# A change to a kernel

A Trainium2 kernel in raw Bass. Each change is traced through the code before it is run; then its result is given, and at the end why.

## The inputs

From the reference program:

~~~python
D_MODEL = 1024
BATCH = 1
SEQ = 2048
DEPTH = 1
N_META = 16
CONV_WIDTH = 512
CONV_K = 31
N_HEADS = 8
HEAD_DIM = 64
ATTN_WIDTH = N_HEADS * HEAD_DIM
Q_BLOCK = 128
N_GROUPS = 8
EXPERTS_PER_GROUP = 8
N_EXPERTS = N_GROUPS * EXPERTS_PER_GROUP
TOP_K = 2
D_EXPERT = 256
ROW_BLOCK = 256
RMS_EPS = 1e-6
LN_EPS = 1e-5
IN_SPLITS = (2 * CONV_WIDTH, ATTN_WIDTH, ATTN_WIDTH, ATTN_WIDTH, N_HEADS, D_MODEL, D_MODEL)
IN_COLS = sum(IN_SPLITS)
kernel_name = "hybrid_conformer_fox_hmoe_block"
_drawn_inputs = setup_inputs
def setup_inputs(seed: int = 0) -> dict:
    key = jax.random.key(seed)
    ks = jax.random.split(key, 24)
    f32 = jnp.float32
    nrm = lambda k, shape, scale: jax.random.normal(k, shape, f32) * scale
    return {
        "x": nrm(ks[0], (BATCH, SEQ, D_MODEL), 1.0),
        "meta": nrm(ks[1], (N_META, D_MODEL), 1.0),
        "norm1_g": 1.0 + nrm(ks[2], (DEPTH, D_MODEL), 0.02),
        "w_in": nrm(ks[3], (DEPTH, D_MODEL, IN_COLS), D_MODEL ** -0.5),
        "b_in": nrm(ks[4], (DEPTH, IN_COLS), 0.02),
        "dw_w": nrm(ks[5], (DEPTH, CONV_K, CONV_WIDTH), CONV_K ** -0.5),
        "dw_b": nrm(ks[6], (DEPTH, CONV_WIDTH), 0.02),
        "conv_ln_g": 1.0 + nrm(ks[7], (DEPTH, CONV_WIDTH), 0.02),
        "conv_ln_b": nrm(ks[8], (DEPTH, CONV_WIDTH), 0.02),
        "w_conv_out": nrm(ks[9], (DEPTH, CONV_WIDTH, D_MODEL), CONV_WIDTH ** -0.5),
        "b_conv_out": nrm(ks[10], (DEPTH, D_MODEL), 0.02),
        "q_norm_g": 1.0 + nrm(ks[11], (DEPTH, HEAD_DIM), 0.02),
        "k_norm_g": 1.0 + nrm(ks[12], (DEPTH, HEAD_DIM), 0.02),
        "b_forget": jax.random.uniform(ks[13], (DEPTH, N_HEADS), f32, 1.0, 3.0),
        "w_attn_out": nrm(ks[14], (DEPTH, ATTN_WIDTH, D_MODEL), ATTN_WIDTH ** -0.5),
        "w_out": nrm(ks[15], (DEPTH, D_MODEL, D_MODEL), D_MODEL ** -0.5),
        "norm2_g": 1.0 + nrm(ks[16], (DEPTH, D_MODEL), 0.02),
        "w_group": nrm(ks[17], (DEPTH, D_MODEL, N_GROUPS), D_MODEL ** -0.5),
        "b_group": nrm(ks[18], (DEPTH, N_GROUPS), 0.01),
        "w_router": nrm(ks[19], (DEPTH, D_MODEL, N_EXPERTS), D_MODEL ** -0.5),
        "b_router": nrm(ks[20], (DEPTH, N_EXPERTS), 0.01),
        "w_gate": nrm(ks[21], (DEPTH, N_EXPERTS, D_MODEL, D_EXPERT), D_MODEL ** -0.5),
        "w_up": nrm(ks[22], (DEPTH, N_EXPERTS, D_MODEL, D_EXPERT), D_MODEL ** -0.5),
        "w_down": nrm(ks[23], (DEPTH, N_EXPERTS, D_EXPERT, D_MODEL), D_EXPERT ** -0.5),
    }
def setup_inputs(seed=0):
    import zlib
    import numpy as np
    out = dict(_drawn_inputs(seed))
    spreads = {}
    factors = {'norm1_g': 3.673,
     'b_in': 2.807,
     'conv_ln_g': 3.786,
     'conv_ln_b': 4.315,
     'b_conv_out': 3.013,
     'q_norm_g': 6.257,
     'k_norm_g': 5.761,
     'norm2_g': 2.751,
     'b_group': 4.077,
     'b_router': 6.298}
    for name, (base, spread) in spreads.items():
        noise = np.random.default_rng([zlib.crc32(name.encode()), seed]).standard_normal(out[name].shape)
        drawn = base * np.exp(spread * noise) if base else spread * noise
        out[name] = __import__('jax').numpy.asarray(drawn.astype(out[name].dtype))
    for name, factor in factors.items():
        out[name] = (out[name] * factor).astype(out[name].dtype)
    return out
~~~

## The kernel

This version passes the check below. Parts that the changes do not touch are left out, as marked.

~~~python
from contextlib import ExitStack
import concourse.bass as bass
import concourse.mybir as mybir
from concourse.alu_op_type import AluOpType as ALU
F32 = mybir.dt.float32
F32R = mybir.dt.float32r
BF16 = mybir.dt.bfloat16
I32 = mybir.dt.int32
U32 = mybir.dt.uint32
ACT = mybir.ActivationFunctionType
AX = mybir.AxisListType
P = 128
D = 1024
DC = D // P
SEQ = 2048
META = 16
L = META + SEQ
NT = SEQ // P
# ... lines 19 to 22 left out
HD = 64
PAIRS = HEADS // 2
GROUPS = 8
PER_GROUP = 8
EXPERTS = GROUPS * PER_GROUP
# ... lines 28 to 44 left out
    def wait(eng, semaphore, value):
        eng.wait_ge(semaphore, value)
        if not isinstance(value, int):
            key = str(eng.engine).split(".")[-1]
            if key not in passed:
                passed[key] = sem(f"waits_passed_{key}")
            eng.sem_inc(passed[key], 1)
# ... lines 52 to 54 left out
def pair_matmuls(pe, out, lhs, rhs, first, last):
    pe.matmul(out, lhs[0], rhs[0], start=first, stop=False)
    pe.matmul(out, lhs[0], rhs[1], start=False, stop=False)
    return pe.matmul(out, lhs[1], rhs[0], start=False, stop=last)
# ... lines 59 to 73 left out
        rows = slice(h * HD, (h + 1) * HD)
# ... lines 75 to 83 left out
def stage_project(nc, x, meta, norm1_g, w_in, b_in, dw_w, dw_b, q_norm_g, k_norm_g, b_forget,
                  conv_d, gate_d, qk_d, v_d, decay_d, first_head):
    with ExitStack() as ctx:
        def sb(name, shape, dt=F32):
            return ctx.enter_context(nc.sbuf_tensor("project_" + name, shape, dt))
        def sem(name):
            return nc.alloc_semaphore("project_" + name)
        wait = register_waits(sem)
# ... lines 92 to 110 left out
        bank = ctx.enter_context(nc.psum_tensor("project_bank", [P, 8, 512], F32))
        consts_zero = sem("consts_zero")
        consts_ready = sem("consts_ready")
# ... lines 114 to 159 left out
        N_FRONT, N_QK, N_V, N_REST = PER_CT * (CT - 1) + 2 + LAST_GATES, 2 * PAIRS, PAIRS, 2 * DC - FRONT_GATES
# ... lines 161 to 247 left out
        def _(pool):
# ... lines 249 to 261 left out
            pool.dma_start(bias[:, 20:36], b_in[COL_G:].rearrange("(t p) -> p t", p=P),
                         allow_slow_non_contiguous=True).then_inc(param_loaded, 16)
            for half in range(2):
                for j, g in enumerate((q_norm_g, k_norm_g)):
                    pool.dma_start(gain_raw[half * HD:(half + 1) * HD, j:j + 1],
                                 g.rearrange("(p o) -> p o", o=1),
                         allow_slow_non_contiguous=True).then_inc(param_loaded, 16)
            pool.dma_start(conv_bias[:, :], dw_b.rearrange("(t p) -> p t", p=P),
                         allow_slow_non_contiguous=True).then_inc(param_loaded, 16)
            pool.dma_start(f_bias[:, 0:1], b_in[COL_F:COL_G].rearrange("(p o) -> p o", o=1),
                         allow_slow_non_contiguous=True).then_inc(param_loaded, 16)
            pool.dma_start(f_bias[:, 1:2], b_forget.rearrange("(p o) -> p o", o=1),
                         allow_slow_non_contiguous=True).then_inc(param_loaded, 16)
            wait(pool, taps_zeroed, 1)
            for t in range(CT):
                pool.dma_start(taps[:, t, 1:TAP_SLOTS],
                             dw_w[:, t * P:(t + 1) * P].rearrange("k p -> p k"),
                         allow_slow_non_contiguous=True).then_inc(param_loaded, 16)
# ... lines 280 to 302 left out
        def _(pe):
# ... lines 304 to 333 left out
            BESIDE = {8: (0, range(0, 3)), 9: (0, range(3, 6)), 10: (0, range(6, 8)),
                      11: (1, range(0, 3)), 12: (1, range(3, 6)), 13: (1, range(6, 8)),
                      14: (2, range(0, 4)), 15: (2, range(4, 8))}
            for t in range(8, NT):
# ... lines 338 to 340 left out
                i, rows = BESIDE[t]
# ... lines 342 to 356 left out
            def pair_tile(it, b):
# ... lines 358 to 364 left out
                first = isinstance(it, int) and it == 0 and b == 0
# ... lines 366 to 387 left out
        def _(act):
# ... lines 389 to 447 left out
            def pair_tile(it, b):
# ... lines 449 to 459 left out
                first = isinstance(it, int) and it * 2 + b == 0
                last = isinstance(it, int) and it * 2 + b == N_QK - 1
# ... lines 462 to 657 left out
def stage_attend(nc, first_head, v_d, o_d, inv_d):
    with ExitStack() as ctx:
        def sb(name, shape, dt=F32):
            return ctx.enter_context(nc.sbuf_tensor("attend_" + name, shape, dt))
        def sem(name):
            return ctx.enter_context(nc.semaphore("attend_" + name))
        wait = register_waits(sem)
        ORDER = [i for j in range(NT // 2) for i in (NT - 1 - j, j)]
        UNITS = 2 * NT
        TILE = [ORDER[u % NT] for u in range(UNITS)]
        N_GROUP = [-(-(i + 2) // 4) for i in TILE]
# ... lines 669 to 693 left out
        t_bank = ctx.enter_context(nc.psum_tensor("attend_t_bank", [P, 3, 512], F32))
        o_bank = ctx.enter_context(nc.psum_tensor("attend_o_bank", [P, 2, 512], F32))
        consts_ready = sem("consts_ready")
# ... lines 697 to 701 left out
        turned = sem("turned")
# ... lines 703 to 780 left out
        def _(pe):
# ... lines 782 to 798 left out
            def turn(it, u, g):
# ... lines 800 to 807 left out
            def times_values(it, u, g):
# ... lines 809 to 815 left out
                last = TILE[u] + 1
# ... lines 817 to 843 left out
        def _(act):
# ... lines 845 to 847 left out
            def exponentials(it, u):
                last = N_GROUP[u] - 1
# ... lines 850 to 860 left out
            def high(it, u, g):
# ... lines 862 to 928 left out
def stage_merge(nc, conv_ln_g, conv_ln_b, w_conv_out, b_conv_out, w_attn_out,
                conv_d, gate_d, o_d, inv_d, merged_d):
    W_CHUNKS = 2 * CT
    with ExitStack() as ctx:
        def sb(name, shape, dt=F32):
            return ctx.enter_context(nc.sbuf_tensor("merge_" + name, shape, dt))
        def sem(name):
            return ctx.enter_context(nc.semaphore("merge_" + name))
        wait = register_waits(sem)
# ... lines 938 to 959 left out
        consts_ready = sem("consts_ready")
# ... lines 961 to 963 left out
        w_ready = sem("w_ready")
# ... lines 965 to 983 left out
        def over_chunks(eng, prepare, product):
            with eng.Fori(0, TC - 1) as c:
                for t in range(DC):
                    product(c, t)
                    prepare(c + 1, t)
            for t in range(DC):
                product(TC - 1, t)
# ... lines 991 to 1008 left out
        def _(sp):
# ... lines 1010 to 1012 left out
            def load_heads(c):
                wait(sp, o_step, c * 8 + 8)
                cols = bass.ds(c * 512, 512)
                for h in range(2):
                    part = slice(h * HD, (h + 1) * HD)
                    sp.dma_start(o_top[part, :, :], o_d[h, c, 0:HD]).then_inc(o_loaded, 16)
                    sp.dma_start(o_low[part, :, :], o_d[h, c, HD:P]).then_inc(o_loaded, 16)
                    rows = inv_d.rearrange("(o t h) n -> h o t n", h=2, o=1)[h][:, :, cols]
# ... lines 1021 to 1031 left out
            for k in range(W_CHUNKS):
# ... lines 1033 to 1038 left out
                if k == 0:
                    for j, g in enumerate((conv_ln_g, conv_ln_b)):
                        sp.dma_start(ln[:, j, :], g.rearrange("(t p) -> p t", p=P),
                                     allow_slow_non_contiguous=True).then_inc(param_loaded, 16)
                    sp.dma_start(b_out[:, :], b_conv_out.rearrange("(t p) -> p t", p=P),
                                 allow_slow_non_contiguous=True).then_inc(param_loaded, 16)
# ... lines 1045 to 1048 left out
            def chunk(c, next_chunks):
                for t in range(DC):
                    store(c, t)
                    if t % 2 and t // 2 + 2 < DC // 2:
                        load_gates(c, t // 2 + 2)
                    elif t % 2 and next_chunks >= 1:
                        load_gates(c + 1, t // 2 + 2 - DC // 2)
                    if t == 5 and next_chunks == 2:
                        load_conv(c + 2)
                if next_chunks == 2:
                    load_heads(c + 2)
# ... lines 1060 to 1077 left out
        def _(pe):
# ... lines 1079 to 1092 left out
            def product(c, t):
# ... lines 1094 to 1096 left out
                for k in range(2):
# ... lines 1098 to 1101 left out
                    for i in range(CT):
                        r = k * CT + i
                        cols = slice(t * P, (t + 1) * P)
# ... lines 1105 to 1111 left out
        def _(act):
            for s in m_stored:
                act.sem_inc(s, 16)
            def high(k):
# ... lines 1116 to 1206 left out
MORE_JOBS = 32
def expert_of(n):
    return n % GROUPS * PER_GROUP + n // GROUPS
def stage_route(nc, x, norm2_g, w_out, w_group, b_group, w_router, b_router,
                merged_d, out, hn_d, table_d, jobs_d, first_weights):
    CHUNK = 4
    NC = NT // CHUNK
    R = GROUPS + EXPERTS
    with ExitStack() as ctx:
        def sb(name, shape, dt=F32):
            return ctx.enter_context(nc.sbuf_tensor("route_" + name, shape, dt))
        def sem(name):
            return ctx.enter_context(nc.semaphore("route_" + name))
        wait = register_waits(sem)
# ... lines 1221 to 1225 left out
        r_hi = sb("r_hi", [P, DC, R], F32R)
        r_lo = sb("r_lo", [P, DC, R], F32R)
# ... lines 1228 to 1235 left out
        hnT_hi = sb("hnT_hi", [P, DC, CHUNK * P], F32R)
        hnT_lo = sb("hnT_lo", [P, DC, CHUNK * P], F32R)
# ... lines 1238 to 1246 left out
        place = sb("place", [P, CHUNK, EXPERTS])
# ... lines 1248 to 1259 left out
        job = sb("job", [MORE_JOBS, 4], I32)
        job_count = sb("job_count", [1, 1], I32)
        ident = sb("ident", [P, P])
        earlier = sb("earlier", [P, P], BF16)
# ... lines 1264 to 1266 left out
        index64_tiled = sb("index64_tiled", [P, CHUNK * EXPERTS])
        empty = first_weights.down[:, 0, :, :].rearrange("p c n -> p (c n)")[:, 0:2 * SEQ * EXPERTS // P].bitcast(I32)
        h_bank = ctx.enter_context(nc.psum_tensor("route_h_bank", [P, 2, 2, 512], F32))
        t_bank = ctx.enter_context(nc.psum_tensor("route_t_bank", [P, 2, 512], F32))
        r_bank = ctx.enter_context(nc.psum_tensor("route_r_bank", [P, 512], F32))
        s_bank = ctx.enter_context(nc.psum_tensor("route_s_bank", [P, 512], F32))
        consts_ready = sem("consts_ready")
# ... lines 1274 to 1278 left out
        w_ready = sem("w_ready")
# ... lines 1280 to 1292 left out
        hn_lo_ready = sem("hn_lo_ready")
        stored = [sem("stored0"), sem("stored1")]
        logits_done = sem("logits_done")
# ... lines 1296 to 1300 left out
        rank_done = sem("rank_done")
        slots_ready = sem("slots_ready")
# ... lines 1303 to 1307 left out
        slot_step = sem("slot_step")
        tiled = sem("tiled")
        final_step = sem("final_step")
        final_stored = sem("final_stored")
        STEPS, EXP_STEP = 32, 21
        block = ctx.enter_context(nc.Block())
# ... lines 1314 to 1334 stand in the diff
        @block.sync
        def _(sp):
            def load_tile(n, b):
                wait(sp, h_ready, n + 1)
                sp.dma_start(raw(m_lo[:, b, :, :]), merged_d[n]).then_inc(m_loaded[b], 16)
                sp.dma_start(x_sb[:, b, :], x_tiles[n]).then_inc(x_loaded[b], 16)
            for k in range(DC):
                if k == 1:
                    load_tile(0, 0)
                if k >= 4:
                    wait(sp, w_ready, k - 3)
                sp.dma_start(w_raw[:, k % 4, :], w_out[k * P:(k + 1) * P, :]).then_inc(w_loaded[k % 4], 16)
            sp.dma_start(r_raw[:, :, 0:GROUPS], w_group.rearrange("(c p) n -> p c n", p=P)).then_inc(r_loaded, 16)
            sp.dma_start(r_raw[:, :, GROUPS:R], w_router.rearrange("(c p) n -> p c n", p=P)).then_inc(r_loaded, 16)
            sp.dma_start(r_bias[0:GROUPS, :], b_group.rearrange("(p o) -> p o", o=1),
                         allow_slow_non_contiguous=True).then_inc(param_loaded, 16)
            sp.dma_start(r_bias[GROUPS:R, :], b_router.rearrange("(p o) -> p o", o=1),
                         allow_slow_non_contiguous=True).then_inc(param_loaded, 16)
            sp.dma_start(gain[:, :], norm2_g.rearrange("(o d) -> o d", o=1).to_broadcast([P, D]))\
              .then_inc(param_loaded, 16)
# ... lines 1355 to 1363 stand in the diff
                first_weights.load_gate_up(sp, e, expert_of(e))
                first_weights.load_down(sp, e, expert_of(e))
# ... lines 1366 to 1368 left out
        def _(pool):
            def chain(m, n):
                m.then_inc(consts_ready, 1)
                wait(pool, consts_ready, n)
            chain(nc.gpsimd.memset(ident[:, :], 0.0), 1)
            chain(nc.gpsimd.affine_select(out=ident[:, :], in_=ident[:, :], compare_op=ALU.not_equal, fill=1.0,
# ... lines 1375 to 1380 left out
            chain(nc.gpsimd.iota(index64[:, :].rearrange("p (g j) -> p g j", j=PER_GROUP),
                                 [[1, GROUPS], [GROUPS, PER_GROUP]], base=0, channel_multiplier=0,
                                 allow_small_or_imprecise_dtypes=True), 6)
            chain(nc.gpsimd.iota(entry[:, :, :], [[0, 2], [P, NT]], base=0, channel_multiplier=1), 7)
            chain(nc.gpsimd.memset(seen[:, :], 0.0), 8)
            chain(nc.gpsimd.memset(empty, EMPTY), 9)
            chain(nc.gpsimd.iota(starts[:, :], [[P, NT - 1]], base=P, channel_multiplier=0,
                                 allow_small_or_imprecise_dtypes=True), 10)
            chain(nc.gpsimd.iota(lane[:, :], [[1, 1]], base=0, channel_multiplier=1,
                                 allow_small_or_imprecise_dtypes=True), 11)
# ... lines 1391 to 1406 stand in the diff
            pe.wait_ge(consts_ready, 11)
# ... lines 1408 to 1416 stand in the diff
                n = c * CHUNK + j
                b = j % 2
                first = isinstance(c, int) and j == 0
                pe.wait_ge(m_lo_ready, n + 1)
                pe.wait_ge(h_ready, n + 1)
                for half in range(2):
                    cols = slice(512 * half, 512 * (half + 1))
                    for i in range(DC):
                        if first and half == 0:
                            pe.wait_ge(w_ready, i + 1)
# ... lines 1427 to 1442 stand in the diff
                        m = nc.tensor.transpose(s_bank[:, j * R:(j + 1) * R], logitT[:, j * P:(j + 1) * P],
                                                ident[0:R, 0:R])
                    m.then_inc(logits_turned, 1)
                elif part == 3 and behind:
                    pe.wait_ge(both_ready, c + 1)
                    for j in range(CHUNK):
                        out = r_bank[:, j * EXPERTS:(j + 1) * EXPERTS]
# ... lines 1450 to 1456 stand in the diff
            pe.wait_ge(final_step, 4)
            nc.tensor.matmul(r_bank[0:MORE_JOBS, 0:EXPERTS], extra16[:, :], earlier[0:EXPERTS, 1:EXPERTS + 1],
                             start=True, stop=True).then_inc(counts_done, 1)
        @block.scalar
        def _(act):
            for s in stored:
                act.sem_inc(s, 32)
            def high_m(c, j):
                n = c * CHUNK + j
                wait(act, m_loaded[j % 2], c * 32 + (16 * (j // 2) + 16))
                nc.scalar.activation(m_hi[:, j % 2, :, :], raw(m_lo[:, j % 2, :, :]), ACT.Copy).then_inc(m_hi_ready, 1)
            for k in range(DC):
                if k == 1:
                    high_m(0, 0)
                wait(act, w_loaded[k % 4], 16 * (k // 4 + 1))
                nc.scalar.activation(w_hi[:, k, :], w_raw[:, k % 4, :], ACT.Copy).then_inc(w_hi_ready, 1)
            wait(act, r_loaded, 32)
            nc.scalar.activation(r_hi[:, :, :], r_raw[:, :, :], ACT.Copy).then_inc(w_hi_ready, 1)
            wait(act, param_loaded, 48)
            def high(c, j):
# ... lines 1477 to 1491 stand in the diff
                wait(act, var_ready, n + 1)
                nc.scalar.activation(stat[:, b, 2:3], stat[:, b, 1:2], ACT.Sqrt).then_inc(root_ready, 1)
                wait(act, hn_ready, n + 1)
                act.dma_start(h_tiles[n], h_sb[:, b, :]).then_inc(stored[b], 16)
                act.dma_start(hn_tiles[n], hn_sb[:, b, :]).then_inc(stored[b], 16)
            def tail(c, part, behind):
                if part == 0 and not behind:
                    high(c, CHUNK - 1)
                elif part == 1 and not behind:
                    wait(act, logits_done, c + 1)
# ... lines 1502 to 1517 stand in the diff
            dve.sem_inc(hn_lo_ready, 1)
            def low_m(c, j):
                wait(dve, m_hi_ready, c * CHUNK + (j + 1))
                nc.vector.tensor_tensor(m_lo[:, j % 2, :, :], raw(m_lo[:, j % 2, :, :]), raw(m_hi[:, j % 2, :, :]),
                                        ALU.subtract).then_inc(m_lo_ready, 1)
            for k in range(DC):
                if k == 1:
                    low_m(0, 0)
                wait(dve, w_hi_ready, k + 1)
                nc.vector.tensor_tensor(w_lo[:, k, :], w_raw[:, k % 4, :], raw(w_hi[:, k, :]), ALU.subtract)\
                  .then_inc(w_ready, 1)
            wait(dve, w_hi_ready, DC + 1)
            nc.vector.tensor_tensor(r_lo[:, :, :], r_raw[:, :, :], raw(r_hi[:, :, :]), ALU.subtract)\
              .then_inc(w_ready, 1)
            wait(dve, param_loaded, 48)
            wait(dve, consts_ready, 11)
            def lower(c, j):
# ... lines 1535 to 1550 stand in the diff
                nc.vector.tensor_tensor(h_sb[:, b, :], h_bank[:, b, :, :].rearrange("p k n -> p (k n)"),
                                        x_sb[:, b, :], ALU.add).then_inc(h_ready, 1)
                wait(dve, squares_summed, n + 1)
                nc.vector.tensor_scalar(s[:, 1:2], s[:, 0:1], 1.0 / D, RMS_EPS, ALU.mult, ALU.add)\
                  .then_inc(var_ready, 1)
                wait(dve, root_ready, n + 1)
                nc.vector.reciprocal(s[:, 3:4], s[:, 2:3]).then_inc(newton_step, 1)
                wait(dve, newton_step, n * 4 + 1)
                nc.vector.scalar_tensor_tensor(out=s[:, 4:5], in0=s[:, 3:4], scalar=s[:, 1:2], in1=s[:, 3:4],
                                               op0=ALU.mult, op1=ALU.mult).then_inc(newton_step, 1)
                wait(dve, newton_step, n * 4 + 2)
                nc.vector.tensor_scalar(s[:, 5:6], s[:, 4:5], -0.5, 1.5, ALU.mult, ALU.add)\
                  .then_inc(newton_step, 1)
                wait(dve, newton_step, n * 4 + 3)
                nc.vector.tensor_tensor(s[:, 6:7], s[:, 5:6], s[:, 3:4], ALU.mult).then_inc(newton_step, 1)
                wait(dve, newton_step, n * 4 + 4)
                nc.vector.scalar_tensor_tensor(out=hn_sb[:, b, :], in0=h_sb[:, b, :], scalar=s[:, 6:7],
                                               in1=gain[:, :], op0=ALU.mult, op1=ALU.mult).then_inc(hn_ready, 1)
# ... lines 1569 to 1572 left out
            def choose(c):
# ... lines 1574 to 1581 left out
                def first_max(values, top, mark):
                    step(v.tensor_reduce(top, values, AX.X, ALU.max))
                    step(v.tensor_tensor(e(9), values, wide(top), ALU.is_equal))
                    step(v.tensor_tensor(e(10), e(9), each_tile(index8[:, :]), ALU.mult))
# ... lines 1586 to 1588 left out
                step(v.tensor_copy(logit[:, :, :], s_bank[:, 0:CHUNK * R].rearrange("p (t n) -> p t n", n=R)))
                groups = logit[:, :, 0:GROUPS]
                experts = logit[:, :, GROUPS:R].rearrange("p t (g j) -> p t g j", j=PER_GROUP)
                first_max(groups, s(0), e(1))
                step(v.tensor_tensor(e(0), groups, wide(s(0)), ALU.subtract))
                p64 = product64[:, :, :]
                step(v.tensor_tensor(p64.rearrange("p t (g j) -> p t g j", j=PER_GROUP), experts,
# ... lines 1596 to 1601 stand in the diff
                first_max(e(4), s(2), e(5))
                step(v.tensor_tensor(s(5), s(2), s(1), ALU.subtract))
                for k in range(2):
# ... lines 1605 to 1609 left out
                    step(v.tensor_tensor(mark, inner, outer, ALU.mult))
                step(v.tensor_tensor(onehot[:, 2, :, :], onehot[:, 0, :, :], onehot[:, 1, :, :], ALU.add))
                for j in range(CHUNK):
                    step(v.tensor_copy(seen16[:, j, :], seen[:, :]))
                    v.tensor_tensor(seen[:, :], seen[:, :], onehot[:, 2, j, :], ALU.add).then_inc(seen_step, 1)
# ... lines 1615 to 1617 left out
                step(v.tensor_reduce(s(3), e(8), AX.X, ALU.add))
                step(v.tensor_scalar(s(4), s(6), 1.0, None, ALU.add))
                step(v.tensor_tensor(s(7), s(3), s(4), ALU.mult))
                step(v.reciprocal(s(8), s(7)))
                cols = bass.ds(c * CHUNK, CHUNK)
                v.tensor_copy(weight[:, 0, cols], s(8)).then_inc(weight_step, 1)
                v.tensor_tensor(weight[:, 1, cols], s(8), s(6), ALU.mult).then_inc(weight_step, 1)
                assert count[0] == STEPS, count[0]
            def find_slots(c):
                v = nc.vector
                wait(dve, rank_done, c + 1)
                v.scalar_tensor_tensor(out=place[:, :, :].rearrange("p t n -> p (t n)"),
                                       in0=r_bank[:, 0:CHUNK * EXPERTS], scalar=float(EXPERTS),
                                       in1=index64_tiled[:, :], op0=ALU.mult, op1=ALU.add).then_inc(slot_step, 1)
                wait(dve, slot_step, c * 5 + 1)
                wait(dve, slots_free, c + 1)
                cols = bass.ds(c * CHUNK, CHUNK)
                v.tensor_copy(entry_now[:, :, :, 0], entry[:, :, cols]).then_inc(slots_ready, 1)
                wait(dve, weight_step, c * 2 + 2)
                v.tensor_copy(entry_now[:, :, :, 1].bitcast(F32), weight[:, :, cols]).then_inc(slots_ready, 1)
                for k in range(2):
                    v.tensor_tensor(product64[:, :, :], place[:, :, :], onehot[:, k, :, :], ALU.mult)\
                     .then_inc(slot_step, 1)
                    wait(dve, slot_step, c * 5 + (2 * k + 2))
                    v.tensor_reduce(slot_f[:, k, :], product64[:, :, :], AX.X, ALU.add).then_inc(slot_step, 1)
                    wait(dve, slot_step, c * 5 + (2 * k + 3))
                    v.tensor_copy(slot[:, k, :], slot_f[:, k, :]).then_inc(slots_ready, 1)
            def tail(c, part, behind):
                if part == 0 and not behind:
                    lower(c, CHUNK - 1)
                elif part == 1 and behind:
                    choose(c)
                elif part == 3 and behind:
                    find_slots(c)
            for j in range(CHUNK):
# ... lines 1653 to 1659 stand in the diff
                wait(dve, final_step, n)
            wait(dve, seen_step, NT)
# ... lines 1662 to 1665 left out
            final(v.tensor_reduce(extra[:, :], exists[:, :], AX.X, ALU.add), 3)
            final(v.tensor_copy(extra16[:, :], extra[:, :].to_broadcast([EXPERTS, MORE_JOBS])), 4)
            wait(dve, counts_done, 2)
            upto = r_bank[0:MORE_JOBS, 0:EXPERTS]
            final(v.tensor_tensor(ended[:, 0, :], upto, lane[:, :].to_broadcast([MORE_JOBS, EXPERTS]), ALU.is_le), 5)
# ... lines 1671 to 1679 left out
            v.scalar_tensor_tensor(out=job[:, 2:3], in0=job_f[:, 0:1], scalar=float(GROUPS), in1=job_f[:, 5:6],
                                   op0=ALU.mult, op1=ALU.add).then_inc(final_step, 1)
            v.tensor_copy(job[:, 1:2], job_f[:, 3:4]).then_inc(final_step, 1)
            v.tensor_copy(job_count[:, :], r_bank[0:1, EXPERTS - 1:EXPERTS]).then_inc(final_step, 1)
# ... lines 1684 to 1697 left out
def stage_experts(nc, weights, hn_d, table_d, jobs_d, out):
# ... lines 1699 to 1701 left out
    with ExitStack() as ctx:
        def sb(name, shape, dt=F32):
            return ctx.enter_context(nc.sbuf_tensor("experts_" + name, shape, dt))
        def sem(name):
            return ctx.enter_context(nc.semaphore("experts_" + name))
        wait = register_waits(sem)
# ... lines 1708 to 1711 left out
        rows = sb("rows", [P, 2, D])
# ... lines 1713 to 1719 left out
        sofar = sb("sofar", [P, 2, D])
        table = sb("table", [P, EXPERTS, 2], I32)
        columns = sb("columns", [P, MORE_JOBS + 2, 2], I32)
        job_sb = sb("job_sb", [1, 2 + 3 * MORE_JOBS], I32)
# ... lines 1724 to 1727 left out
        gu_bank = ctx.enter_context(nc.psum_tensor("experts_gu_bank", [P, 2, 512], F32))
        x_bank = ctx.enter_context(nc.psum_tensor("experts_x_bank", [P, 2, 512], F32))
# ... lines 1730 to 1735 stand in the diff
        columns_loaded = sem("columns_loaded")
        rows_loaded = [sem("rows_loaded0"), sem("rows_loaded1")]
# ... lines 1738 to 1753 left out
        y_free = sem("y_free")
# ... lines 1755 to 1765 left out
        def further_count(eng):
            wait(eng, jobs_loaded, 16)
            count = eng.value_load(job_sb[0:1, 0:1], min_val=0, max_val=MORE_JOBS)
            if eng is nc.vector:
                with eng.If(count > 0):
                    wait(eng, columns_loaded, count * 16)
            return count
        def over_further_jobs(eng, count, parts):
# ... lines 1774 to 1780 left out
            with eng.Fori(0, MORE_JOBS // LISTS) as many:
                with eng.If(many * LISTS < count):
                    with eng.Fori(0, LISTS // 2) as few:
                        i = many * (LISTS // 2) + few
                        with eng.If(i * 2 < count):
# ... lines 1786 to 1790 left out
                            eng.sem_inc(pair_passed[key], 1)
                    eng.sem_inc(pair_passed[key], 1)
        @block.sync
        def _(sp):
            sp.dma_start(table[:, :, :], table_rows[0:P, :, :]).then_inc(table_loaded, 16)
            sp.dma_start(job_sb[:, 0:1 + 3 * MORE_JOBS], jobs_d).then_inc(jobs_loaded, 16)
# ... lines 1797 to 1799 left out
            def load_further(n, b, e):
                if isinstance(n, int):
# ... lines 1802 to 1804 left out
                weights.load_gate_up(sp, b, e)
                load_down(n, b, e)
# ... lines 1807 to 1818 stand in the diff
                with sp.If(i * LISTS < count):
                    for k in range(LISTS):
# ... lines 1821 to 1827 left out
            with sp.Fori(1, PER_GROUP) as j:
                for g in range(GROUPS):
                    load_gate_up(j * GROUPS + g, g % 2, j + g * PER_GROUP)
# ... lines 1831 to 1837 stand in the diff
            over_further_jobs(sp, count, [(1, further)])
        @block.gpsimd
        def _(pool):
            def chain(m, n):
                m.then_inc(consts_ready, 1)
                wait(pool, consts_ready, n)
# ... lines 1844 to 1852 stand in the diff
                pool.indirect_dma_start(
                    out=rows[:, b, :], out_offset=None, in_=hn_d,
                    in_offset=bass.IndirectOffsetOnAxis(ap=from_row[:, b:b + 1], axis=0),
                    bounds_check=SEQ - 1, oob_is_err=False).then_inc(rows_loaded[b], 16)
            def gather_sofar(n, b):
                wait(pool, sofar_row_ready, n + 1)
                wait(pool, y_ready, n + 1)
                pool.indirect_dma_start(
                    out=sofar[:, b, :], out_offset=None, in_=out,
                    in_offset=bass.IndirectOffsetOnAxis(ap=sofar_row[:, b:b + 1], axis=0),
                    bounds_check=SEQ - 1, oob_is_err=False).then_inc(sofar_loaded[b], 16)
            def scatter(n, b):
                wait(pool, y_ready, n + 3)
                pool.indirect_dma_start(
                    out=out, out_offset=bass.IndirectOffsetOnAxis(ap=to_row[:, b, 0:1], axis=0),
                    in_=y_sb[:, b, :], in_offset=None,
                    bounds_check=SEQ - 1, oob_is_err=False).then_inc(y_scattered[b], 16)
            def scattered(b, q):
                wait(pool, y_scattered[b], q * 16 + 16)
                pool.sem_inc(y_free, 1)
            def step(n, b, q, before, after):
                if after == 2:
                    gather(n + 2, b)
                if before >= 1:
                    gather_sofar(n - 1, 1 - b)
                if before >= 3:
# ... lines 1879 to 1886 stand in the diff
                gather(EXPERTS, 0)
            last = EXPERTS // 2 - 1
            gather_sofar(EXPERTS - 2, 0)
            scattered(0, last - 1)
            scatter(EXPERTS - 3, 1)
            scattered(1, last - 1)
# ... lines 1893 to 1896 left out
            even = MORE_JOBS * 2 - 2
# ... lines 1898 to 1900 left out
        def _(pe):
            pe.sem_inc(x_turned, 2)
# ... lines 1903 to 1909 stand in the diff
                by_chunk = rows[:, b, :].rearrange("t (p c) -> t c p", c=DC)
                for c in range(DC):
# ... lines 1912 to 1914 left out
            def gate_up(n, b, half):
# ... lines 1916 to 1918 left out
                for c in range(KH * half, KH * (half + 1)):
                    m = pair_matmuls(nc.tensor, gu_bank[:, b, :], (xT_hi[:, b, c, :], xT_lo[:, b, c, :]),
# ... lines 1921 to 1936 left out
            def down(n, b, q):
# ... lines 1938 to 1940 left out
                for half in range(2):
                    cols = slice(512 * half, 512 * (half + 1))
# ... lines 1943 to 1968 left out
        def _(act):
# ... lines 1970 to 1977 left out
            def high_x(n, b):
                wait(act, x_turned, n + 3)
                wait(act, gu_done, n + 1)
                nc.scalar.activation(xT_hi[:, b, :, :], x_bank[:, :, :].rearrange("p k (c t) -> p (k c) t", t=P),
                                     ACT.Copy).then_inc(x_hi_ready, 1)
# ... lines 1983 to 1986 left out
            def take_hidden(n, b):
                wait(act, hidden_turned, n + 3)
                wait(act, down_done, n + 1)
                nc.scalar.activation(hT[:, b, :, :], gu_bank[:, b, 0:DE].rearrange("p (c t) -> p c t", t=P),
                                     ACT.Copy).then_inc(hT_ready, 1)
# ... lines 1992 to 2012 left out
        def _(dve):
# ... lines 2014 to 2040 left out
            def take_list(n, b, entries):
                wait(dve, y_free, n + 1)
                nc.vector.tensor_copy(to_row[:, b:b + 1, :], entries).then_inc(to_row_ready, 1)
            def add_y(n, b, q):
# ... lines 2045 to 2047 left out
                nc.vector.scalar_tensor_tensor(out=y_sb[:, b, :], in0=y_bank[:, b, :, :].rearrange("p k n -> p (k n)"),
                                               scalar=to_row[:, b, 1:2].bitcast(F32), in1=sofar[:, b, :],
                                               op0=ALU.mult, op1=ALU.add).then_inc(y_ready, 1)
            def list_of(n):
                return table[:, n:n + 1, :] if isinstance(n, int) else table[:, bass.ds(n, 1), :]
            def step(n, b, q, before, after):
                if before >= 1:
                    times_up(n - 1, 1 - b)
                if after >= 2:
# ... lines 2057 to 2060 left out
                    take_list(n - 2, b, list_of(n - 2))
                    add_y(n - 2, b, q - 1)
                if after >= 1:
# ... lines 2064 to 2069 stand in the diff
            lower_gate_up(0, 0, 0)
            lower_gate_up(0, 0, 1)
            lower_x(0, 0)
            def further_list(n):
                j = n - EXPERTS
                return columns[:, j:j + 1, :] if isinstance(j, int) else columns[:, bass.ds(j, 1), :]
# ... lines 2076 to 2093 left out
def hybrid_block(nc, x, meta, norm1_g, w_in, b_in, dw_w, dw_b, conv_ln_g, conv_ln_b, w_conv_out, b_conv_out,
# ... lines 2095 to 2108 left out
    jobs_d = scratch("jobs_d", [1, 1 + 3 * MORE_JOBS], I32)
# ... lines 2110 to 2144 left out
~~~

## The check

Each version is built for the chip and then run in the instruction-level simulator with its race detector on. The run must end, and the outputs must be finite and agree with the reference within bounds. A version can fail by a data race, a semaphore race, a deadlock, NaN or inf, wrong values, a read of memory that it has not written, or a refusal by the build. The simulator fills memory that was never written with NaN and refuses most reads of bytes that still belong to an earlier tile. The race detector takes semaphore waits and drains, with what follows from them, as order. Queue order serves between TensorE's matmuls and transposes, except in the row-tile case below; on another engine it does not order a compute instruction's write after an earlier compute instruction's read, whatever the distance. It also counts as data races, when nothing orders them, two engines on one PSUM bank and 32-partition quadrant, reads included; two matmuls from different row tiles of one tiling mode into one bank and quadrant; and two Pool instructions in which different Q7 cores both read or both write the same 16 partitions, the cores being counted from each operand's start partition. A wait on an engine's compute instruction covers its earlier compute instructions. Most reads of SBUF or PSUM bytes last written under another tensor's name are refused, padding included.

## Change 1, to the kernel above

~~~diff
--- before.py
+++ after.py
@@ -1314,21 +1314,18 @@
         x_tiles = x.rearrange("(t p) d -> t p d", p=P)
         h_tiles = out.rearrange("(t p) d -> t p d", p=P)
         hn_tiles = hn_d.rearrange("(t p) d -> t p d", p=P)
-        def over_chunks(eng, tile, tail, after):
-            for j in range(CHUNK):
-                tile(0, j)
-                if j:
-                    after(0, j - 1)
-            def chunk(c):
+        def turned(n):
+            return t_bank if n < NT - 1 else h_bank[:, n % 2 ^ 1]
+        def over_chunks(tile, tail, after):
+            for c in range(NC):
                 for j in range(CHUNK):
                     tile(c, j)
-                    tail(c - 1, j, False)
+                    if c:
+                        tail(c - 1, j, False)
                     if j:
                         after(c, j - 1)
-                    tail(c - 1, j, True)
-            with eng.Fori(1, NC - 1) as c:
-                chunk(c)
-            chunk(NC - 1)
+                    if c:
+                        tail(c - 1, j, True)
             for j in range(CHUNK):
                 tail(NC - 1, j, False)
                 tail(NC - 1, j, True)
@@ -1355,9 +1352,8 @@
             load_tile(1, 1)
             wait(sp, consts_ready, 11)
             sp.dma_start(table_d.rearrange("(p n) o -> p (n o)", p=P), empty).then_inc(table_cleared, 16)
-            with sp.Fori(1, NT // 2) as it:
-                for b in range(2):
-                    load_tile(it * 2 + b, b)
+            for n in range(2, NT):
+                load_tile(n, n % 2)
             wait(sp, w_ready, DC + 1)
             wait(sp, table_cleared, 16)
             for e in range(2):
@@ -1391,16 +1387,16 @@
             wait(pool, table_cleared, 16)
             pool.sem_inc(slots_free, 1)
             def scatter(c):
-                wait(pool, slots_ready, c * 4 + 4)
-                for j in range(CHUNK):
-                    for k in range(2):
+                for k in range(2):
+                    wait(pool, slots_ready, c * 4 + (3 + k))
+                    for j in range(CHUNK):
                         pool.indirect_dma_start(
                             out=table_d, out_offset=bass.IndirectOffsetOnAxis(
                                 ap=slot[:, k, j:j + 1], axis=0),
                             in_=entry_now[:, k, j, :], in_offset=None).then_inc(scattered, 16)
                 wait(pool, scattered, c * (32 * CHUNK) + 32 * CHUNK)
                 pool.sem_inc(slots_free, 1)
-            with pool.Fori(0, NC) as c:
+            for c in range(NC):
                 scatter(c)
         @block.tensor
         def _(pe):
@@ -1408,9 +1404,10 @@
             def turn(c, j):
                 n = c * CHUNK + j
                 pe.wait_ge(hn_ready, n + 1)
-                pe.wait_ge(hn_lo_ready, n + 1)
+                if n < NT - 1:
+                    pe.wait_ge(hn_lo_ready, n + 1)
                 for i in range(DC):
-                    m = nc.tensor.transpose(t_bank[:, i // 4, (i % 4) * P:(i % 4 + 1) * P],
+                    m = nc.tensor.transpose(turned(n)[:, i // 4, (i % 4) * P:(i % 4 + 1) * P],
                                             hn_sb[:, j % 2, i * P:(i + 1) * P], ident[:, :])
                 m.then_inc(hn_turned, 1)
             def tile(c, j):
@@ -1427,16 +1424,22 @@
                         m = pair_matmuls(nc.tensor, h_bank[:, b, half, :], (m_hi[:, b, i, :], m_lo[:, b, i, :]),
                                          (w_hi[:, i, cols], w_lo[:, i, cols]), i == 0, i == DC - 1)
                 m.then_inc(h_done, 1)
+            def logits(c, first, end):
+                pe.wait_ge(hn_lo_ready, c * CHUNK + (end + 1))
+                pe.wait_ge(w_ready, DC + 1)
+                cols = slice(first * P, end * P)
+                for i in range(DC):
+                    m = pair_matmuls(nc.tensor, r_bank[0:R, cols], (r_hi[:, i, :], r_lo[:, i, :]),
+                                     (hnT_hi[:, i, cols], hnT_lo[:, i, cols]), i == 0, i == DC - 1)
+                return m
             def tail(c, part, behind):
+                last = c == NC - 1
                 if part == 0 and not behind:
+                    if last:
+                        logits(c, 0, CHUNK // 2)
                     turn(c, CHUNK - 1)
                 elif part == 1 and not behind:
-                    pe.wait_ge(hn_lo_ready, c * CHUNK + (CHUNK + 1))
-                    pe.wait_ge(w_ready, DC + 1)
-                    for i in range(DC):
-                        m = pair_matmuls(nc.tensor, r_bank[0:R, :], (r_hi[:, i, :], r_lo[:, i, :]),
-                                         (hnT_hi[:, i, :], hnT_lo[:, i, :]), i == 0, i == DC - 1)
-                    m.then_inc(logits_done, 1)
+                    logits(c, CHUNK // 2 if last else 0, CHUNK).then_inc(logits_done, 1)
                 elif part == 1:
                     pe.wait_ge(logitT_ready, c + 1)
                     for j in range(CHUNK):
@@ -1450,7 +1453,7 @@
                         nc.tensor.matmul(out, earlier[:, :], both16[:, j, :], start=True, stop=False)
                         m = nc.tensor.matmul(out, ones16[:, :], seen16[:, j, :], start=False, stop=True)
                     m.then_inc(rank_done, 1)
-            over_chunks(pe, tile, tail, turn)
+            over_chunks(tile, tail, turn)
             pe.wait_ge(final_step, 1)
             nc.tensor.matmul(s_bank[0:EXPERTS, 0:1], both16[:, 0, :], ones16[:, 0:1], start=True, stop=True)\
               .then_inc(counts_done, 1)
@@ -1477,15 +1480,16 @@
                 n = c * CHUNK + j
                 wait(act, hn_turned, n + 1)
                 nc.scalar.activation(hnT_hi[:, :, j * P:(j + 1) * P],
-                                     t_bank[:, :, :].rearrange("p b (c t) -> p (b c) t", t=P), ACT.Copy)\
+                                     turned(n)[:, :, :].rearrange("p b (c t) -> p (b c) t", t=P), ACT.Copy)\
                   .then_inc(hn_hi_ready, 1)
             def tile(c, j):
                 n = c * CHUNK + j
                 b = j % 2
-                if j < CHUNK - 1:
+                if j == CHUNK - 1:
+                    if c < NC - 1:
+                        high_m(c + 1, 0)
+                elif j < CHUNK - 2 or c == 0:
                     high_m(c, j + 1)
-                elif not (isinstance(c, int) and c == NC - 1):
-                    high_m(c + 1, 0)
                 wait(act, h_ready, n + 3)
                 nc.scalar.activation(hn_sb[:, b, :], h_sb[:, b, :], ACT.Square, accum_out=stat[:, b, 0:1])\
                   .then_inc(squares_summed, 1)
@@ -1502,16 +1506,17 @@
                     nc.scalar.activation(logitT[:, :], r_bank[0:R, :], ACT.Identity, bias=r_bias[:, 0:1])\
                       .then_inc(logitT_ready, 1)
                 elif part == 1:
+                    if c < NC - 1:
+                        high_m(c + 1, CHUNK - 1)
                     wait(act, choice_step, c * STEPS + EXP_STEP)
                     nc.scalar.activation(eight[:, 8, :, :], eight[:, 0, :, :], ACT.Exp).then_inc(exp_ready, 1)
                     nc.scalar.activation(small[:, 6, :], small[:, 5, :], ACT.Exp).then_inc(exp_ready, 1)
-            over_chunks(act, tile, tail, high)
+            over_chunks(tile, tail, high)
             wait(act, final_step, 17)
             act.dma_start(jobs_d[:, 0:1], job_count[:, :]).then_inc(final_stored, 16)
-            for k in range(3):
-                act.dma_start(jobs_d[:, 1 + MORE_JOBS * k:1 + MORE_JOBS * (k + 1)].rearrange("o j -> j o"),
-                              job[:, k:k + 1], allow_slow_non_contiguous=True).then_inc(final_stored, 16)
-            wait(act, final_stored, 64)
+            act.dma_start(jobs_d[:, 1:1 + 3 * MORE_JOBS].rearrange("o (j k) -> (o j) k", k=3),
+                          job[:, 0:3], allow_slow_non_contiguous=True).then_inc(final_stored, 16)
+            wait(act, final_stored, 32)
         @block.vector
         def _(dve):
             dve.sem_inc(h_ready, 2)
@@ -1535,16 +1540,17 @@
                 n = c * CHUNK + j
                 wait(dve, hn_hi_ready, n + 1)
                 nc.vector.tensor_tensor(hnT_lo[:, :, j * P:(j + 1) * P],
-                                        t_bank[:, :, :].rearrange("p b (c t) -> p (b c) t", t=P),
+                                        turned(n)[:, :, :].rearrange("p b (c t) -> p (b c) t", t=P),
                                         raw(hnT_hi[:, :, j * P:(j + 1) * P]), ALU.subtract).then_inc(hn_lo_ready, 1)
             def tile(c, j):
                 n = c * CHUNK + j
                 b = j % 2
                 s = stat[:, b, :]
-                if j < CHUNK - 1:
+                if j == CHUNK - 1:
+                    if c < NC - 1:
+                        low_m(c + 1, 0)
+                elif j < CHUNK - 2 or c == 0:
                     low_m(c, j + 1)
-                elif not (isinstance(c, int) and c == NC - 1):
-                    low_m(c + 1, 0)
                 wait(dve, x_loaded[b], c * 32 + (16 * (j // 2) + 16))
                 wait(dve, stored[b], c * 64 + (32 * (j // 2) + 32))
                 wait(dve, h_done, n + 1)
@@ -1596,6 +1602,8 @@
                                      e(1).rearrange("p t (g o) -> p t g o", o=1)
                                          .to_broadcast([P, CHUNK, GROUPS, PER_GROUP]), ALU.mult))
                 step(v.tensor_reduce(e(2), p64.rearrange("p t (g j) -> p t j g", j=PER_GROUP), AX.X, ALU.add))
+                if c < NC - 1:
+                    low_m(c + 1, CHUNK - 1)
                 first_max(e(2), s(1), e(3))
                 step(v.scalar_tensor_tensor(out=e(4), in0=e(3), scalar=-3e38, in1=e(2),
                                             op0=ALU.mult, op1=ALU.add))
@@ -1653,7 +1661,7 @@
                 nc.vector.tensor_copy(index64_tiled[:, j * EXPERTS:(j + 1) * EXPERTS], index64[:, :])\
                   .then_inc(tiled, 1)
             wait(dve, tiled, CHUNK)
-            over_chunks(dve, tile, tail, lower)
+            over_chunks(tile, tail, lower)
             v = nc.vector
             def final(m, n):
                 m.then_inc(final_step, 1)
@@ -1730,6 +1738,7 @@
         y_bank = ctx.enter_context(nc.psum_tensor("experts_y_bank", [P, 2, 2, 512], F32))
         consts_ready = sem("consts_ready_e")
         table_loaded = sem("table_loaded")
+        rows_zeroed = sem("rows_zeroed")
         jobs_loaded = sem("jobs_loaded")
         gu_loaded = weights.gate_up_loaded
         down_loaded = weights.down_loaded
@@ -1807,12 +1816,13 @@
             def load_down(n, b, e):
                 wait(sp, down_done, n + 1)
                 weights.load_down(sp, b, e)
+            wait(sp, rows_loaded[0], 16)
             load_gate_up(2, 0, expert_of(2))
             load_gate_up(3, 1, expert_of(3))
             count = further_count(sp)
             def load_list(j):
-                first = sp.value_load(job_sb[0:1, bass.ds(j + (1 + MORE_JOBS), 1)], min_val=0, max_val=SEQ - P)
-                n = sp.value_load(job_sb[0:1, bass.ds(j + (1 + 2 * MORE_JOBS), 1)], min_val=0, max_val=EXPERTS - 1)
+                first = sp.value_load(job_sb[0:1, bass.ds(j * 3 + 2, 1)], min_val=0, max_val=SEQ - P)
+                n = sp.value_load(job_sb[0:1, bass.ds(j * 3 + 3, 1)], min_val=0, max_val=EXPERTS - 1)
                 sp.dma_start(columns[:, bass.ds(j, 1), :], table_rows[bass.ds(first, P), bass.ds(n, 1), :],
                              allow_slow_non_contiguous=True).then_inc(columns_loaded, 16)
             with sp.Fori(0, MORE_JOBS // LISTS) as i:
@@ -1831,7 +1841,7 @@
                     load_down(j * GROUPS + (g - 1), 1 - g % 2, j + ((g - 1) * PER_GROUP if g else EXPERTS - PER_GROUP - 1))
             load_down(EXPERTS - 1, 1, EXPERTS - 1)
             def further(n, b, q):
-                j = n - EXPERTS + 1
+                j = (n - EXPERTS) * 3 + 1
                 e = sp.value_load(job_sb[0:1, j:j + 1] if isinstance(j, int) else job_sb[0:1, bass.ds(j, 1)],
                                   min_val=0, max_val=EXPERTS - 1)
                 load_further(n, b, e)
@@ -1844,9 +1854,6 @@
             chain(nc.gpsimd.memset(ident[:, :], 0.0), 1)
             chain(nc.gpsimd.affine_select(out=ident[:, :], in_=ident[:, :], compare_op=ALU.not_equal, fill=1.0,
                                           base=0, pattern=[[-1, P]], channel_multiplier=1), 2)
-            chain(nc.gpsimd.memset(rows[:, :, :], 0.0), 3)
-            chain(nc.gpsimd.memset(sofar[:, :, :], 0.0), 4)
-            pool.sem_inc(y_free, 2)
             def gather(n, b):
                 wait(pool, index_ready, n + 1)
                 wait(pool, x_turned, n + 1)
@@ -1879,8 +1886,11 @@
                     scattered(1 - b, q + (b - 2))
                 if before >= 2:
                     scatter(n - 2, b)
+            wait(pool, rows_zeroed, 1)
             gather(0, 0)
             gather(1, 1)
+            chain(nc.gpsimd.memset(sofar[:, :, :], 0.0), 3)
+            pool.sem_inc(y_free, 2)
             over_first_jobs(pool, step)
             count = further_count(pool)
             with pool.If(count > 0):
@@ -1903,7 +1913,7 @@
             pe.sem_inc(gu_done, 2)
             pe.sem_inc(down_done, 2)
             pe.sem_inc(hidden_turned, 2)
-            pe.wait_ge(consts_ready, 4)
+            pe.wait_ge(consts_ready, 2)
             def turn_rows(n, b, q):
                 pe.wait_ge(rows_loaded[b], q * 16 + 16)
                 pe.wait_ge(x_lo_ready, n + 1)
@@ -2064,6 +2074,7 @@
                     lower_x(n + 1, 1 - b)
                     lower_gate_up(n + 1, 1 - b, 0)
                     lower_gate_up(n + 1, 1 - b, 1)
+            nc.vector.memset(rows[:, :, :], 0.0).then_inc(rows_zeroed, 1)
             wait(dve, table_loaded, 16)
             index(0, 0, list_of(0))
             index(1, 1, list_of(1))
~~~

### Trace

**Step 1. The hunks, in order.**
- `over_chunks` (route): `Fori` becomes Python loops. `turned(n)` picks `t_bank`, or `h_bank[:, n % 2 ^ 1]` for n = 15.
- SP tile loads: unrolled, n = 2..15.
- Pool `scatter`: k becomes the outer loop, waiting on `slots_ready` at 4c+3 and then 4c+4.
- PE `turn`: drops the `hn_lo_ready` wait for n = 15 and writes `turned(n)`.
- PE `logits(c, first, end)`: for chunk 3, tokens 0..255 are issued in part 0 and 256..511 in part 1, into `r_bank`.
- ACT/DVE `high`, `lower`: read `turned(n)`.
- ACT/DVE `tile`: for c ≥ 1, `high_m`/`low_m` of tile 3 move into the previous chunk's tail.
- `jobs_d`: one interleaved store of `job[:, 0:3]`; reader indices become j*3+1, +2, +3.
- Experts: `rows` is zeroed on DVE with `rows_zeroed`; `sofar` is zeroed after two gathers; `consts_ready` thresholds move; SP waits on `rows_loaded[0]`.

**Step 2. Unrolled order.** For c = 0: tile(0,0); tile(0,1), after(0,0); and so on. For c = 1, j = 3: tile(1,3), tail(0,3,False), after(1,2), tail(0,3,True). After c = 3 come tail(3,0,False), tail(3,0,True), and so on to part 3. This is the old order with integers for registers.

**Step 3. `turned(15)`.** `%` binds before `^`, so 15 % 2 ^ 1 = 0 and the target is `h_bank[:, 0]`, shape [P, 2, 512], which matches `t_bank`. Its last user is tile 14: PE wrote it, and DVE read it in the add that increments `h_ready`. Does `turn(3,3)` follow that read? It waits `pe.wait_ge(hn_ready, n + 1)` = 16, an increment of DVE's tile 15, later on DVE than tile 14's add. A wait on an engine's compute instruction covers its earlier compute instructions, so the read is closed. The dropped `hn_lo_ready` wait protected `t_bank`, which is not written here. ACT reads after `hn_turned` 16 and DVE after `hn_hi_ready` 16. No later tile uses `h_bank`.

**Step 4. Moved `high_m`/`low_m`.** For c = 1, ACT issues high_m(1,1) at j = 0, high_m(1,2) at j = 1, then high_m(1,3) in tail(0,1,True), then at j = 3 high_m(2,0). The increment order 1, 2, 3, 0 is kept, so `m_hi_ready` counts still name the right tile. Slot 1 of `m_hi` was read by PE in tile (1,1). ACT has by then passed `wait(act, h_ready, n + 3)` for n = 5, value 8, which with the initial 2 means six adds, each after `h_done`. Slot 1 is free.

DVE's low_m(1,3) sits inside `choose(0)`, after its own tile(1,1). Can it deadlock with ACT? ACT issues high_m(1,3) before its `choice_step` wait, and SP's load of tile 7 needs `h_ready` 8, which DVE gives in tile(1,1), earlier. No cycle. For c = 3 both guards `c < NC - 1` skip the nonexistent chunk 4, and chunk 3's tile 3 comes from c = 2.

**Step 5. `scatter`.** `find_slots` increments `slots_ready` four times: two entry copies, then slot 0, then slot 1. At 4c+3 the entries and `slot[:, 0]` are written; at 4c+4 `slot[:, 1]`. DVE's overwrite of `entry_now` for chunk c + 1 waits on `slots_free` c+2, raised after all eight DMAs have landed. Is `slot[:, 1]` written while k = 0 DMAs read `slot[:, 0]`? Those are different bytes.

**Step 6. The split logits against `r_bank`.** The PE writes and the DVE read of `r_bank` in question, in each engine's program order:
- PE: at c = 3, j = 3, tail(2,3,True) waits `both_ready` 3, writes `r_bank[:, 0:256]` with the rank matmuls and increments `rank_done` to 3. The next call is tail(3,0,False), where `logits(c, 0, CHUNK // 2)` writes `r_bank[0:72, 0:256]`.
- DVE: tail(2,3,True) runs `find_slots(2)`, which waits `rank_done` 3 and reads `in0=r_bank[:, 0:CHUNK * EXPERTS]`, 256 columns on all 128 partitions.

What orders the logits write after that DVE read? Between them PE waits only for `hn_lo_ready` at `c * CHUNK + (end + 1)` = 12 + 3 = 15, and `w_ready` 9.

The count starts at 1 from `dve.sem_inc(hn_lo_ready, 1)` and each `lower` adds 1, so 15 is reached by lower of n = 13, `lower(3,1)`. DVE calls that as after(3,1) at j = 2, before tile(3,3) and before `find_slots(2)`. Even `lower(3,2)`, value 16, precedes tail(2,3,True). So 15 says nothing about the read.

**Step 7. Could another wait supply the order?** `both_ready` 3 comes from the choice of chunk 2, made in tail(2,1,True) at j = 1, earlier on DVE. `hn_ready` 16, waited for in `turn(3,3)`, comes after the split logits on PE, and is raised in tile(3,3), also before `find_slots(2)`. The rank branch ends at `m.then_inc(rank_done, 1)` with no wait after it, and all of its lines are printed.

In the old code the first logits of chunk 3 stood in part 1 behind `hn_lo_ready` 17, which is `lower(3,3)` from DVE's tail(3,0,False), after `find_slots(2)`. That wait carried the order, and the early half no longer has it.

The DVE read starts at the earliest when `rank_done` reaches 3, and the PE is free to start the logits at that same moment. The operands overlap in columns 0..255 on partitions 0..71, and the quadrants coincide. The PSUM page of the Trainium skill says a TensorE write and a VectorE read on one bank and quadrant at once is a collision, with wrong data for the reader. This access pair is unordered on every schedule.

**Step 8. The second half of the logits.** Its `start` clears bits over the whole bank, but the first group has already stopped and only bits are cleared, not data (PSUM page). `hn_lo_ready` 17 covers it. No further fault here.

**Step 9. Jobs.** `job[:, 0:3]` is [32, 3] and lands at 1 + 3j + k. The readers use 3j+1, 3j+2 and 3j+3, for j ≤ 31 at most 96, inside 98 columns. `final_stored` becomes 2 × 16 = 32, which agrees.

**Step 10. Experts.** `gather(0,0)` waits `rows_zeroed` 1, raised by DVE's memset of `rows`, before the gathers write. `sofar` is zeroed before `y_free` gets its 2, and DVE's `take_list` waits on `y_free` ahead of `add_y`. SP's wait on `rows_loaded[0]` needs index, `x_turned` (initially 2) and the table, all independent of that SP wait as far as printed. PE needs `consts_ready` 2 for `ident` only. Any remaining waits on `consts_ready` in ACT or DVE would stand in lines that are not printed.

**Step 11. Weighing.** The moves of tiles, scatter, jobs and zeroing close on printed lines. The early `logits(3, 0, 2)` writes `r_bank` with nothing holding it behind `find_slots(2)`'s read. Since that pair is unordered on every schedule and comes in the route stage, before any change in the experts stage, the forecast is a data race on `r_bank` between TensorE and VectorE; wrong slots would only follow from it.

Verdict before the run: it fails with a data race (chance of passing: 4 in 100).

### Result

The version failed with a data race.

~~~text
PsumBankConflict: PSUM bank conflict (core 0): DVE READ(route_r_bank) and the earlier PE WRITE(route_r_bank) both use PSUM bank 6, partitions 0-31, and nothing orders them: the earlier instruction is PE instruction #9385 and engine DVE is only synchronized with PE instructions through #9361.
Prior Instruction I-17813 :  PE Matmult out=[dt.float32@route_r_bank_set:[[512, 72], [1, 256]]] in=[dt.float32r@route_hnT_hi_set+3584:[[4096, 128], [1, 256]], dt.float32r@route_r_lo_set+504:[[576, 128], [1, 72]]] start_tensor_calc=False stop_tensor_calc=True tile_size=(128, 128) tile_position=(0, 0) 
Current Instruction I-18703 : DVE TensorScalarPtr wait:S[route_rank_done]>=3 out=[dt.float32@route_place_set:[[256, 128], [1, 256]]] in=[dt.float32@route_r_bank_set:[[512, 128], [1, 256]], 64, dt.float32@route_index64_tiled_set:[[256, 128], [1, 256]]] op0=AluOpType.mult reverse0=False op1=AluOpType.add reverse1=False apply_transpose=False is_tensor_scalar_addr=False is_scalar_tensor_tensor=True is_tensor_tensor_scan=False negate_second_output=False  update:S[route_slot_step]++1
~~~

## Trying a fix

Step 6 found it: PE #9385 is the last of the 24 early `logits` matmuls issued after #9361, the rank matmul behind `rank_done` 3. The DVE read is `find_slots(2)`, which raises `slot_step` to 11; PE must wait for that before the early half.

~~~diff
--- before.py
+++ after.py
@@ -1437,4 +1437,5 @@
                 if part == 0 and not behind:
                     if last:
+                        pe.wait_ge(slot_step, (c - 1) * 5 + 1)
                         logits(c, 0, CHUNK // 2)
                     turn(c, CHUNK - 1)
~~~

Each `find_slots` raises `slot_step` five times, first with its `r_bank` read, so 11 is chunk 2's read. Its later increments follow on DVE behind a wait for 11. That read needs only `rank_done` 3, already issued by PE, so no cycle forms. The early half stays ahead of `turn(3,3)`. The remaining risk is a fault hidden so far in the experts stage, where some lines are not printed. Chance of passing: 87 in 100.

The patched version passed the check.

The run confirms that `pe.wait_ge(slot_step, (c - 1) * 5 + 1)` orders the early half after the read, without a deadlock or a further fault; it was not run on a chip. The patch cures the fault. It gives up overlap with tile 15's normalization, since DVE raises `hn_ready` 16 before that read. It also holds `turn(3, 3)`; placing the wait and the early half after that call would free it.

## Why change 1 failed

The rule is in the check and the Trainium skill's PSUM page: a TensorE write and a VectorE read in one bank and quadrant need an order between them. Before the change, the wait for `hn_lo_ready` ahead of all of chunk 3's logits gave it. Where the two overlap on the chip, the run ends with the collision error and the read mostly gets wrong data (this kernel was not run there).

The trace in hindsight. The forecast of a data race was right. Steps 6 and 7 decided it and hold: the first recounts what `hn_lo_ready` 15 covers, and the second rules out the other waits. Step 10 rests partly on left-out lines of the experts stage, which the failing run's report does not reach. The patched version keeps those changes and passes the check, as do the moves closed in Steps 3, 4, 5 and 9.

To carry over. When matmuls into a shared PSUM bank are moved earlier, recount which instruction supplies each remaining wait's value, and check that at least one of them is ordered after the other engine's last read of that bank; a wait on the operands frees the destination only where its value is raised after that read.
